# A change to a kernel

A Trainium2 kernel in raw Bass. Each change is traced through the code before it is run; then its result is given, and at the end why.

## The inputs

From the reference program:

~~~python
D_MODEL = 1024
BATCH = 1
SEQ = 256
DEPTH = 2
D_MIX = D_MODEL
D_FF = 2816
NSA_HEADS = 8
NSA_KV_GROUPS = 2
NSA_HEAD_DIM = 64
NSA_GROUP_SIZE = NSA_HEADS // NSA_KV_GROUPS
NSA_OUT = NSA_HEADS * NSA_HEAD_DIM
NSA_KV_DIM = NSA_KV_GROUPS * NSA_HEAD_DIM
CMP_BLOCK = 32
CMP_STRIDE = 16
SLC_BLOCK = 64
SLC_TOPK = 8
WINDOW = 512
Q_BLOCK = 128
POOL_WINDOWS = (2, 4, 8, 16)
POOL_GROUPS = 4
POOL_GROUP_DIM = 64
POOL_DIM = POOL_GROUPS * POOL_GROUP_DIM
GLA_HEADS = 4
GLA_KEY_DIM = 32
GLA_VAL_DIM = 64
GLA_GATE_RANK = 16
GLA_TAU = 16.0
GLA_CHUNK = 64
GLA_QK = GLA_HEADS * GLA_KEY_DIM
GLA_OUT = GLA_HEADS * GLA_VAL_DIM
IN_SPLITS = (NSA_OUT, NSA_KV_DIM, NSA_KV_DIM, NSA_KV_DIM, NSA_KV_DIM, NSA_KV_DIM, NSA_KV_DIM,
             3 * NSA_HEADS, POOL_DIM, GLA_QK, GLA_QK, GLA_OUT, GLA_GATE_RANK, GLA_OUT)
D_IN = NSA_OUT + 6 * NSA_KV_DIM + 3 * NSA_HEADS + POOL_DIM + 2 * GLA_QK + 2 * GLA_OUT + GLA_GATE_RANK
ALPHA = (2.0 * DEPTH) ** 0.25
LN_EPS = 1e-5
def setup_inputs(seed=0):
    out = dict(first_inputs(seed))
    for name, value in second_inputs(seed + 1).items():
        if name != "x":
            out[name + "_2"] = value
    return out
def setup_inputs(seed=0):
    import zlib
    import numpy as np
    out = dict(_drawn_inputs(seed))
    spreads = {}
    factors = {'cmp_pe': 3.684,
     'gla_ba': 3.363,
     'gla_norm_g': 3.501,
     'ada_b_2': 2.834,
     'ln_mix_b_2': 3.331,
     'ln_ffn_g_2': 8.388,
     'ln_ffn_b_2': 9.415,
     'mlstm_conv_b_2': 4.379,
     'mlstm_norm_w_2': 35.122,
     'mlstm_skip_2': 42.294,
     's5_lambda_re_2': 64.0,
     's5_lambda_im_2': 54.36,
     's5_b_re_2': 47.824,
     's5_b_im_2': 63.448,
     's5_c_re_2': 63.232,
     's5_c_im_2': 49.792,
     's5_log_dt_2': 40.752,
     's5_b_glu_2': 23.86,
     'ln_mix_g_2': 3.007}
    for name, (base, spread) in spreads.items():
        noise = np.random.default_rng([zlib.crc32(name.encode()), seed]).standard_normal(out[name].shape)
        drawn = base * np.exp(spread * noise) if base else spread * noise
        out[name] = __import__('jax').numpy.asarray(drawn.astype(out[name].dtype))
    for name, factor in factors.items():
        out[name] = (out[name] * factor).astype(out[name].dtype)
    return out
~~~

## The kernel

This version passes the check below. Parts that the changes do not touch are left out, as marked.

~~~python
from contextlib import ExitStack
import numpy as np
import concourse.bass as bass
from concourse import mybir
F32 = mybir.dt.float32
F32R = mybir.dt.float32r
U32 = mybir.dt.uint32
ALU = mybir.AluOpType
ACT = mybir.ActivationFunctionType
AX_X = mybir.AxisListType.X
P = 128
SEQ = 256
NT = SEQ // P
D = 1024
KD = D // P
DEPTH = 2
D_FF = 2816
CHUNK = 512
# ... lines 19 to 47 left out
SLOT = KD * CHUNK
# ... lines 49 to 81 left out
    at, cols, start = {}, [], 0
    for name, a in parts.items():
        a = np.asarray(a, np.float32)
        at[name] = (start, a.shape[1])
# ... lines 86 to 99 left out
        self.at = {n: i + 1 for i, n in enumerate(self.names)}
        assert len(self.at) == len(self.names)
        self.made = 0
    def inc(self, name, rep=0):
        assert self.at[name] + rep * len(self.names) == self.made + 1, (name, self.names[self.made % len(self.names)])
        self.made += 1
        return self.sem, 1
    def after(self, name, rep=0):
        return self.sem, rep * len(self.names) + self.at[name]
class Panel:
    def __init__(self, slot, landed, over, before):
        self.slot, self.landed, self.over, self.before = slot, landed, over, before
# ... lines 112 to 115 left out
    def take(self, slot=None, dmas=1, over=None):
        if slot is None:
            slot = self.next
            self.next = (slot + 1) % SLOTS
        self.landed[slot][0] += 16 * dmas
        if over is None:
            self.uses[slot] += 1
            over = self.freed[slot], self.uses[slot]
        before, self.over[slot] = self.over[slot], [over, over]
        return Panel(slot, self.landed[slot][0], over, [b for i, b in enumerate(before) if b is not None and b not in before[:i]])
    def take_place(self, place, over):
        slot, at = divmod(place, 2)
        self.landed[slot][at] += 16
        before, self.over[slot][at] = self.over[slot][at], over
# ... lines 130 to 132 left out
        self.place, self.landed, self.before = place, landed, before
# ... lines 134 to 142 left out
HALF = SLOT // 2
# ... lines 144 to 150 left out
def program(nc, A, out, const_at, stages, ctx):
    def sb(name, shape, dt=F32):
        return ctx.enter_context(nc.sbuf_tensor(name, shape, dt))
    def sem(name):
        return ctx.enter_context(nc.semaphore(name))
    psum = ctx.enter_context(nc.psum_tensor("psum", [P, 8, 512], F32))
    n_const = sum(n for _, n in const_at.values())
    consts = sb("consts", [P, n_const])
    def const(name):
        start, n = const_at[name]
        return consts[:, start:start + n]
    ident, ones = const("ident"), const("ones")
# ... lines 163 to 193 left out
    places = (("ring", [P, SLOTS, SLOT]), ("tail", [P, HALF]), ("xT", [P, KD, SEQ]), ("z", [P, NT, D]), ("arena", [P, ARENA]))
    with ExitStack() as named:
        ring, tail, xT, z, arena = (named.enter_context(nc.sbuf_tensor(n, shape, F32)) for n, shape in places)
    ring_r, tail_r, xT_r, z_r, arena_r = (sb(n + "_r", shape, F32R) for n, shape in places)
    class Carve:
        def __init__(self, start=0, end=ARENA, of=None):
            self.at, self.end, self.of = start, end, arena if of is None else of
        def take(self, *dims, parts=P):
            n = int(np.prod(dims))
            v = self.of[0:parts, self.at:self.at + n]
            self.at += n
            assert self.at <= self.end, (self.at, self.end)
            if len(dims) == 1:
                return v
            names = "abcd"[:len(dims)]
            return v.rearrange(f"p ({' '.join(names)}) -> p {' '.join(names)}", **dict(zip(names[1:], dims[1:])))
    cv = Carve()
# ... lines 211 to 286 left out
    mlV = Events(sem("ml_dve"), ["xl0", "lo0", "xl1", "xl2", "lo1"] +
# ... lines 288 to 291 left out
                  "hs00", "hs01", "hs02", "hs03", "yl00", "yl01", "mv1", "hn1", "hs10", "hs11", "yl02", "yl03",
                  "hs12", "hs13", "yl10", "yl11", "wl20", "wl21", "wl30", "wl31", "yl12", "yl13"])
    mlG = Events(sem("ml_pool"), ["zeros"] + [f"y{i}" for i in turned])
    S5_UNITS = 2 * KD
    def s5_pe_order():
        names = []
        for n in range(S5_UNITS + 1):
# ... lines 299 to 304 stand in the diff
                names.append(f"kb{k - 1}")
            if odd:
                names.append(f"ct{k}")
            elif k >= 2:
                names.append(f"y{k - 2}")
        return names + [f"y{KD - 1}"]
    def s5_act_order():
        names = ["bt4", "bt5"]
        for k in range(KD):
            if k + 1 < KD:
                names.append(f"phase{k + 1}")
            names.append(f"ct{k}")
            if k >= 1:
                names.append(f"kc{k - 1}")
            names.append(f"cr{k}")
            names += [f"abs{k + 1}", f"rot{k + 1}"] if k + 1 < KD else ["gelu0", "xh0"]
            if k == 0:
                names += ["bt6", "bt7"]
        return names + [f"kc{KD - 1}"]
    def s5_dve_order():
# ... lines 325 to 337 stand in the diff
                 ["ones", "bias", "up0", "up1", "up2", "gelu1", "xh1", "up3", "sig00", "sig01"] +
                 [f"up{i}" for i in range(4, 8)] + ["sig10", "sig11"])
    s5V = Events(sem("s5_dve"), ["lam_dt", "turn", "b_wide", "b_next", "angle0"] + s5_dve_order())
    s5G = Events(sem("s5_pool"), ["ct_clear"] + [n for k in range(KD) for n in (f"x{2 * k}", f"x{2 * k + 1}", f"c{k}")])
    rg = Ring(ring_freed)
    PN = {}
    def plan_ffn(key):
# ... lines 345 to 350 left out
    for st in stages:
# ... lines 352 to 373 left out
        elif st == "s5":
            for name in "sx":
                PN["s5", "scratch_" + name] = rg.take(dmas=0, over=s5P.after("y7") if name == "x" else s5G.after(f"x{S5_UNITS - 1}"))
            for i in range(4):
                PN["s5", "glu", i] = rg.take(i, over=s5P.after(("gate01", "val01", "gate11", "val11")[i]))
# ... lines 379 to 391 left out
        slot, at = divmod(pn.place, 2)
        n = pn.landed if e is None else e * STRIDE["landed"][slot][at] + pn.landed
        return (ring_landed, half_landed)[at][slot], n
    def place(pn, of=None):
        slot, at = divmod(pn.place, 2)
        return (ring if of is None else of)[:, slot, at * HALF:(at + 1) * HALF]
# ... lines 398 to 416 left out
    def start_sp(sp):
        sp.dma_start(ident, A["consts"][:, 0:P]).then_inc(consts_landed, 16)
# ... lines 419 to 463 left out
    def columns_act(act):
        act.wait_ge(param_cols, 4)
        act.copy(cols_a[:, :], psum[:, 0, 0:120]).then_inc(param_ready, 1)
        act.copy(cols_b[:, :], psum[:, 1, 0:110]).then_inc(param_ready, 1)
        act.copy(lam[:, :], psum[:, 2, 0:96]).then_inc(param_ready, 1)
        act.copy(pe_col[:, :, :], psum[:, 3, 0:4 * CMP_BLOCK].rearrange("p (v j) -> p v j", v=4)).then_inc(param_ready, 1)
# ... lines 470 to 480 left out
    def columns_dve(dve):
        dve.wait_ge(params_landed, NPARAM[0])
        dve.tensor_copy(lam_nat[64:96, :].rearrange("s (g p) -> s g p", g=2),
                        dt_nat[64:96, :].unsqueeze(2).to_broadcast([32, 2, S5_P])).then_inc(param_rows, 1)
    def start_pe(pe):
        pe.wait_ge(consts_landed, 16)
        for _ in range(8):
            pe.matmul(psum[:, 4, 0:P], ident, ident, start=True, stop=True)
# ... lines 489 to 491 left out
    def columns_pe(pe):
        pe.wait_ge(params_landed, NPARAM[0])
        pe.wait_ge(param_rows, 2)
        pe.transpose(psum[:, 0, 0:120], cols_a_nat[0:120, :], ident[0:120, 0:120]).then_inc(param_cols, 1)
        pe.transpose(psum[:, 1, 0:110], cols_b_nat[0:110, :], ident[0:110, 0:110]).then_inc(param_cols, 1)
        pe.transpose(psum[:, 2, 0:96], lam_nat[:, :], ident[0:96, 0:96]).then_inc(param_cols, 1)
        for v in range(4):
            last = pe.transpose(psum[:, 3, v * CMP_BLOCK:(v + 1) * CMP_BLOCK],
                                pe_nat[:, v, :, :].rearrange("j a d -> j (a d)"), ident[0:CMP_BLOCK, 0:CMP_BLOCK])
# ... lines 501 to 514 left out
    def copy_xT_act(act, q, t):
        for b in range(2):
# ... lines 517 to 520 left out
            act.copy(dst, psum[:, i, :].rearrange("p (k n) -> p k n", k=4)).then_inc(xT_ready, 1)
# ... lines 522 to 539 left out
    def split_xT_dve(dve, q, t):
        for b in range(2):
# ... lines 542 to 544 left out
            dve.tensor_tensor(xT_r[:, part[0], part[1]], psum[:, i, :].rearrange("p (k n) -> p k n", k=4),
                              xh[:, t, part[0], :], ALU.subtract).then_inc(xl_ready, 1)
# ... lines 547 to 549 left out
    def split_u_dve(dve, n, t):
        part = slice(t * P, (t + 1) * P)
        dve.wait_ge(xh_ready, NT * n + t + 1)
        dve.tensor_tensor(xT_r[:, :, part], xT[:, :, part], xh[:, t, :, :], ALU.subtract).then_inc(xl_ready, 2)
# ... lines 554 to 702 left out
        def __init__(self, key, tiles=NT, e=None):
# ... lines 704 to 723 left out
        def before(self, g, lag=2):
# ... lines 725 to 747 left out
    def ffn_pe(pe, r):
        key, e, tiles = r.key, r.e, r.tiles
# ... lines 750 to 758 left out
        def half_up(i):
            kind, c, j = half_of(i)
            low = place(PN[key, i], ring_r)
# ... lines 762 to 766 left out
            low = low.rearrange("p (k n) -> p k n", n=w)
# ... lines 768 to 839 left out
        def last_halves():
            q = [q for q in FFN_OF if FFN_OF[q] == r.n][0]
            last = range(FFN_HALVES - UPPERS, FFN_HALVES)
            for t in range(tiles):
                for i in last:
# ... lines 845 to 848 left out
                    low = place(PN[key, i], ring_r).rearrange("p (f n) -> p f n", n=D)
# ... lines 850 to 871 left out
        def half_down(i):
            f0 = half_of(i)[1]
            last_half = i == FFN_HALVES - 1
            low = place(PN[key, i], ring_r)
# ... lines 876 to 880 left out
            low = low.rearrange("p (f n) -> p f n", n=D)
# ... lines 882 to 909 left out
        def mod(c):
# ... lines 911 to 915 left out
            if v in (2, 5):
                row = 4 * l + 2 * (v // 3) + part
                pe.matmul(dst[0:1, :], ones[:, 0:1], ada_acc[:, :], start=True, stop=False)
                pe.matmul(dst[0:1, :], ident[0:8, row:row + 1], ada_gb[:, :], start=False, stop=True).then_inc(mod_done, 1)
# ... lines 920 to 971 left out
        before = PN[r.key, "upper"][i // 2].before if r.e is None and i < UPPERS else []
# ... lines 973 to 978 left out
    def lower_dve(dve, r, i):
        raw, low = place(PN[r.key, i]), place(PN[r.key, i], ring_r)
        dve.wait_ge(upper_ready, r.halves + (i + 1))
        dve.tensor_tensor(low, raw, upper[i % UPPERS], ALU.subtract).then_inc(lower_ready, 1)
# ... lines 983 to 989 left out
        tiles = r.tiles
# ... lines 991 to 1040 left out
    def ffn_dve(dve, step, r):
        tiles = r.tiles
# ... lines 1043 to 1054 left out
        def lower_h(c):
            nf = CHUNKS[c][1] // P
            for t in range(tiles):
                part = slice(4 * c, 4 * c + nf), slice(t * P, (t + 1) * P)
                dve.wait_ge(hT_ready, r.first + (tiles * c + t + 1))
                dve.tensor_tensor(r.hTl[:, part[0], part[1]],
                                  r.banks(c, t)[0][:, 0:nf * P].rearrange("p (f n) -> p f n", f=nf),
                                  r.hT[:, part[0], part[1]], ALU.subtract).then_inc(hL_ready, 1)
        has_mod = r.n is not None and r.n < 4
        for i in range(FFN_HALVES):
# ... lines 1065 to 1090 left out
                    ada(dve, step, r.n, UP_END[i], 0)
                    ada(dve, step, r.n, UP_END[i], 1)
            if r.n == 3 and "s5" in stages and i == UP_HALVES + 4:
                s5_turns_dve(dve, step)
            if r.n == 3 and "s5" in stages and i == UP_HALVES + 6:
                s5_discrete_dve(dve, step)
# ... lines 1097 to 1102 stand in the diff
            if r.last and i == 6:
                named_dve(dve, step)
            if r.last and UP_HALVES + 2 <= i < UP_HALVES + 8:
                summed_dve(dve, i - UP_HALVES - 2)
            if i in (UP_HALVES + 2, UP_HALVES + 3) and tiles == 1 and not r.last:
                gathered_dve(dve, r.e + 1, (i - UP_HALVES - 2,))
            if i in (UP_HALVES + 5, UP_HALVES + 6) and tiles == 1 and not r.last:
                gathered_lower_dve(dve, r.e + 1, (i - UP_HALVES - 5,))
    def ada(dve, step, n, c, j):
# ... lines 1112 to 1117 left out
        sums = ada_acc[:, j * (CHUNK // 2):(j + 1) * (CHUNK // 2)]
        for k in range(KD):
            src = ada_w[:, j, k, :]
            if k == 0:
                ins = dve.tensor_scalar(sums, src, cond[:, k:k + 1], None, ALU.mult)
            else:
                ins = dve.scalar_tensor_tensor(sums, src, cond[:, k:k + 1], sums, ALU.mult, ALU.add)
# ... lines 1125 to 1129 left out
    def mod_out(dve, n, c, sums):
# ... lines 1131 to 1134 left out
        if v in (2, 5):
# ... lines 1136 to 1138 left out
            dve.tensor_scalar(gate_row[0:1, j % 2, :], sums[0:1, :], 1.0, None, ALU.add).then_inc(mod_ready, 1)
        else:
            bias = cols_b[:, l * 48 + a * 4:l * 48 + a * 4 + 4]
            dve.scalar_tensor_tensor(mod_col[:, l, v, part * 4:part * 4 + 4], sums[:, 0:4],
# ... lines 1143 to 1164 left out
    cv = Carve()
# ... lines 1166 to 1199 left out
    cv = Carve(cv.at, of=arena_r)
# ... lines 1201 to 1203 left out
    out_upper = [arena_r[:, out_at + j * HALF:out_at + (j + 1) * HALF].rearrange("p (k n) -> p k n", n=CHUNK) for j in range(3)] + \
                [tail_r[:, :].rearrange("p (k n) -> p k n", n=CHUNK)]
    def out_half(l, j, of=None):
        slot = (ring if of is None else of)[:, PN["mix", l, "out", j // 2].slot, (j % 2) * HALF:(j % 2 + 1) * HALF]
# ... lines 1208 to 1218 left out
    def out_low_dve(dve, l, j):
        dve.wait_ge(*outH.after(f"w{j}", l))
        dve.tensor_tensor(out_half(l, j, ring_r), out_half(l, j), out_upper[j], ALU.subtract).then_inc(*outL.inc(f"w{j}", l))
    def bank(i):
        return psum[:, i, :]
# ... lines 1224 to 1250 left out
    def mix_acc(t):
        first = 0 if t == 0 else 6
        return psum[:, first:first + 2, :].rearrange("p b n -> p (b n)")
    def mix_pe(pe, l, q):
# ... lines 1255 to 1269 left out
        def scores(i):
# ... lines 1271 to 1277 left out
            for j in range(nr):
                for g in range(GROUPS):
                    rows_ = group_rows(g)
# ... lines 1281 to 1308 left out
        def mixed(t, i, ks):
# ... lines 1310 to 1313 left out
            for k in ks:
                high, low = out_upper[2 * i + k // 4][:, k % 4, :], out_half(l, 2 * i + k // 4, ring_r)[:, k % 4, :]
# ... lines 1316 to 1430 left out
        for pair in range(2):
# ... lines 1432 to 1434 left out
            for i in (2 * pair, 2 * pair + 1):
                dst = half(0, pair)[group_rows(i % 2), :]
                mm = pe.matmul(dst[:, P:SEQ], u_sb[:, 1, i * HD:(i + 1) * HD], bands[:, i, SEQ:SEQ + P], start=False, stop=True,
                               skip_group_check=True)
# ... lines 1439 to 1560 left out
    def mix_dve(dve, step, l):
# ... lines 1562 to 1573 left out
        dve.tensor_tensor_scan(gl_b, const("gla_go"), gl_min, 0.0, ALU.mult, ALU.add).then_inc(*mixV.inc("gl_b", l))
# ... lines 1575 to 1594 left out
        for n, (of, first) in enumerate(((5, SEQ), (4, 0), (5, 0))):
# ... lines 1596 to 1664 left out
        dve.tensor_tensor(vblk[:, :, :, :].rearrange("p r g d -> p g r d"),
# ... lines 1666 to 1668 left out
                          .to_broadcast([P, GROUPS, REP, HD]), ALU.mult).then_inc(*mixV.inc("vblk", l))
# ... lines 1670 to 1712 left out
        def low_o(t):
            dve.wait_ge(*mixA.after(f"oT{t}", l))
            dve.tensor_tensor(xT_r[:, 0:REP, t * P:(t + 1) * P], bank(1 + 2 * t).rearrange("p (r n) -> p r n", r=REP),
                              xh[:, t, 0:REP, :], ALU.subtract).then_inc(*mixedL.inc(f"oT{t}", l))
# ... lines 1717 to 1757 left out
    def out_raw(i, j, of=None):
# ... lines 1759 to 1781 left out
    def out_lower_dve(dve, i, j):
        dve.wait_ge(*mlA.after(f"wh{i}{j}"))
        dve.tensor_tensor(out_raw(i, j, ring_r), out_raw(i, j), out_high(i, j), ALU.subtract).then_inc(*mlV.inc(f"wl{i}{j}"))
# ... lines 1785 to 1829 left out
    def ml_half(j, of=None):
# ... lines 1831 to 1841 left out
    def ml_lower_dve(dve, j):
        dve.wait_ge(*mlA.after(f"up{j}"))
        dve.tensor_tensor(ml_half(j, ring_r), ml_half(j), ml_upper[j % 2], ALU.subtract).then_inc(*mlV.inc(f"lo{j}"))
# ... lines 1845 to 1853 left out
    def ml_split_dve(dve, i):
        k, n = ml_part(i)
        dve.wait_ge(*mlA.after(f"xh{i}"))
        dve.tensor_tensor(xT_r[:, k, n], xT[:, k, n], ml_xh[:, k, n], ALU.subtract).then_inc(*mlV.inc(f"xl{i}"))
    def mlstm_pe(pe):
# ... lines 1859 to 1874 left out
        def first_products():
            dst, low = fill_bank("in0"), ml_half(0, ring_r)
# ... lines 1877 to 1894 left out
        for j in range(1, 2 * NP2):
            dst = fill_bank(f"in{j}")
            pe.wait_ge(*mlV.after(f"lo{j}"))
            low = ml_half(j, ring_r)
# ... lines 1899 to 1909 left out
        for which, src in enumerate((xc, xm)[::-1]):
            for ct in range(ML_T):
# ... lines 1912 to 1915 left out
                rows_ = slice(32 * (ct % 4), 32 * (ct % 4 + 1))
# ... lines 1917 to 2098 left out
    def mlstm_dve(dve, step):
# ... lines 2100 to 2103 left out
        def build_bd(buf, w, name):
            dve.tensor_tensor(block_diag(buf),
                              w.unsqueeze(2).to_broadcast([P, ML_T, P // QKV_BLOCK, QKV_BLOCK]),
                              const("blk4").unsqueeze(1).unsqueeze(3).to_broadcast([P, ML_T, P // QKV_BLOCK, QKV_BLOCK]),
                              ALU.mult).then_inc(*mlV.inc(name))
        for j in range(NP2):
# ... lines 2110 to 2124 left out
            if j == 6:
                for o in range(QKV_BLOCK):
                    ins = dve.tensor_scalar(ml_spread[:, o, :].rearrange("p (n i) -> p n i", i=QKV_BLOCK),
                                            const("blk4").unsqueeze(2).to_broadcast([P, P // QKV_BLOCK, QKV_BLOCK]),
                                            const("lane4")[:, o:o + 1], None, ALU.mult)
# ... lines 2130 to 2134 left out
        for o in range(QKV_BLOCK):
            by_o = qkv_w[:, :, :, o].rearrange("p i t -> p (i t)").unsqueeze(2).to_broadcast([P, 3 * ML_T, 2 * ML_HEADS])
# ... lines 2137 to 2164 left out
        dve.tensor_tensor(gts[:, :, :], bank(7)[:, 0:2 * 2 * ML_HEADS].rearrange("p (t g) -> p t g", t=NT),
                          gate_b[:, :].unsqueeze(1).to_broadcast([P, NT, 2 * ML_HEADS]), ALU.add).then_inc(*mlV.inc("gts"))
# ... lines 2167 to 2170 left out
        dve.scalar_tensor_tensor(logf[:, :, :], gts[:, :, ML_HEADS:], 0.0, logf[:, :, :], ALU.min, ALU.subtract)\
# ... lines 2172 to 2175 left out
        link(dve.tensor_tensor(ml_a[:, :, :], gts[:, :, 0:ML_HEADS], f_ps, ALU.subtract))
        for b in PN["ml", "scratch_s"].before:
            dve.wait_ge(*b)
        for t in range(NT):
            ins = dve.tensor_tensor(diag[:, t, :, :], ident.unsqueeze(1).to_broadcast([P, ML_HEADS, P]),
                                    ml_a[:, t, :].unsqueeze(2).to_broadcast([P, ML_HEADS, P]), ALU.mult)
# ... lines 2182 to 2185 left out
        causal = const("causal")[:, P:2 * P].unsqueeze(1).to_broadcast([P, ML_HEADS, P])
# ... lines 2187 to 2216 left out
        def normalized(t, ins):
# ... lines 2218 to 2223 left out
            for hh in range(ML_HEADS):
                ins = dve.tensor_scalar(hn[:, t, hh * ML_HD:(hh + 1) * ML_HD], bank(VALUE_BANKS[t * ML_HEADS + hh]),
                                        ml_mv[:, t, hh, 0:1], ml_rs[:, t, hh:hh + 1], ALU.subtract, ALU.mult)
# ... lines 2227 to 2264 left out
                own = slice(4 * i, 4 * i + 4), slice(t * P, (t + 1) * P)
                pool.tensor_tensor(xc[:, own[0], own[1]], xc[:, own[0], own[1]], sz[:, own[0], own[1]], ALU.mult)\
                    .then_inc(*mlG.inc(f"y{t}{i}"))
    QUAD = 4
    TURN = 6.2831850
    PAIRS = SEQ // 2
# ... lines 2271 to 2276 stand in the diff
    c_part = cv.take(2, QUAD, 2 * S5_H)
    assert cv.at <= 3 * HALF
    sig = Carve(2 * HALF).take(2 * NT, CHUNK)
    cv = Carve(3 * HALF)
    BT = cv.take(2, 2, KD, P)
    CT = cv.take(2, 3, QUAD, 2 * S5_H)
    h_parts_end = 2 * FT * SEQ
    assert cv.at <= h_parts_end
    cv = Carve(h_parts_end)
    rot_even = cv.take(2, QUAD, PAIRS)
    phase = cv.take(QUAD, PAIRS)
    CT_next = cv.take(2, 3, QUAD, 2 * S5_H)
    glu_ones = Carve(cv.at, of=arena_r).take(P, parts=1)
    assert cv.at + P <= y_end - HALF
    glu_hi = [of.rearrange("p (k n) -> p k n", n=CHUNK) for of in
              (tail_r[:, :], arena_r[:, 3 * HALF:4 * HALF], arena_r[:, 4 * HALF:5 * HALF], arena_r[:, 0:HALF])]
    bias_hi, bias_low = arena_r[0:1, y_end:y_end + HALF], arena_r[0:1, y_end - HALF:y_end]
    y_row = y_sum[:, :, :].rearrange("p t d -> p (t d)")
    b_wide, b_next = (row.rearrange("p (a s g h) -> p a s g h", a=2, s=S5_T, g=2) for row in (y_row, arena[:, y_end:y_end + HALF]))
    z_row = z[:, :, :].rearrange("p t d -> p (t d)")
    b_nat = z_row[:, 0:1024].rearrange("p (a s h) -> p a s h", a=2, s=S5_T)
    whole_first, whole = (psum[:, b, :].rearrange("p (j n) -> p j n", n=PAIRS) for b in (3, 4))
    steps = const("steps").rearrange("p (m i) -> p i m", i=2)[:, 0, :]
    b_t1, b_t2 = [z_row[:, 1024 + 512 * i:1536 + 512 * i].rearrange("p (s h) -> p s h", s=S5_T) for i in range(2)]
    cv = Carve(ada_w_end)
    lam_dt, turn, l_mag, l_sin, l_cos, l_abs, l_kr, l_ki, l_den, l_t1, l_t2, l_mag2, l_lr, l_kr2, l_ki2 = (
        cv.take(S5_T) for _ in range(15))
# ... lines 2304 to 2311 left out
    def s5_discrete_act(act):
        act.wait_ge(*s5V.after("lam_dt"))
        act.activation(l_mag, lam_dt, ACT.Exp).then_inc(*s5A.inc("mag"))
        act.wait_ge(*s5V.after("turn"))
# ... lines 2316 to 2319 left out
        act.activation(l_mag2, lam_dt, ACT.Exp, scale=2.0).then_inc(*s5A.inc("mag2"))
    def s5_turns_dve(dve, step):
# ... lines 2322 to 2325 left out
        dve.tensor_tensor(lam_dt, l_re, l_abs, ALU.mult).then_inc(*s5V.inc("lam_dt"))
        link(dve.scalar_tensor_tensor(l_t1, l_im, 1.0 / (2.0 * np.pi), l_abs, ALU.mult, ALU.mult))
        link(dve.tensor_scalar(l_t2, l_t1, ROUND, ROUND, ALU.add, ALU.subtract))
        dve.tensor_tensor(turn, l_t1, l_t2, ALU.subtract).then_inc(*s5V.inc("turn"))
# ... lines 2330 to 2333 left out
    def s5_discrete_dve(dve, step):
# ... lines 2335 to 2339 left out
        link(dve.tensor_scalar(l_cos, l_lr, 1.0, None, ALU.subtract))
        link(dve.tensor_tensor(l_sin, l_sin, l_mag, ALU.mult))
        for out_, p_, q_, op in ((l_kr, l_re, l_im, ALU.add), (l_ki, l_im, l_re, ALU.subtract)):
# ... lines 2343 to 2346 left out
            else:
                link(dve.tensor_tensor(out_, l_t2, l_t1, ALU.subtract))
            link(dve.tensor_tensor(out_, out_, l_den, ALU.mult))
        for out_, other, op in ((l_kr2, l_ki, ALU.subtract), (l_ki2, l_kr, ALU.add)):
# ... lines 2351 to 2353 left out
    def s5_scale_b_dve(dve, step, piece):
# ... lines 2355 to 2360 left out
        kr, ki = (v.unsqueeze(2).to_broadcast([P, S5_T, S5_H]) for v in ((l_kr, l_ki), (l_kr2, l_ki2))[later])
        own = const("b_own").unsqueeze(1).unsqueeze(3).to_broadcast([P, S5_T, 2, S5_H])
        dve.tensor_tensor(b_t1, kr, b_nat[:, part, :, :], ALU.mult)
        link(dve.tensor_tensor(b_t2, ki, b_nat[:, 1 - part, :, :], ALU.mult))
        link(dve.tensor_tensor(b_t1, b_t1, b_t2, ALU.add if part else ALU.subtract))
        ins = dve.tensor_tensor(wide[:, part, :, :, :], b_t1.unsqueeze(2).to_broadcast([P, S5_T, 2, S5_H]), own, ALU.mult)
        if part == 0:
            link(ins)
        else:
            ins.then_inc(*s5V.inc(("b_wide", "b_next")[later]))
            dve.wait_ge(*s5V.after(("b_wide", "b_next")[later]))
    def s5_states():
        s, xs = (slot_of(PN["s5", name]) for name in ("scratch_s", "scratch_x"))
        return (s.rearrange("p (i a j n) -> p i a j n", i=8, a=2, j=2),
                xs.rearrange("p (i a j n) -> p i a j n", i=2, a=4, j=QUAD))
    def s5_unit(n):
        k, u = divmod(n, 2)
        return k, (rot_even, rot_odd)[k % 2][:, :, 2 * u:2 * u + 2, :], slice(2 * u, 2 * u + 2)
# ... lines 2379 to 2385 stand in the diff
        sp.wait_ge(halves_used, 5 * FFN_HALVES)
        for i, part in enumerate(("re", "im")):
            src = A[f"s5_c_{part}_2"][0].rearrange("(t g) h p -> (g h) t p", g=KD)
            for copy in range(2):
                sp.dma_start(c_nat[:, i, :, copy * S5_P:(copy + 1) * S5_P], src).then_inc(c_landed, 16)
        sp.wait_ge(x_ready, NT * 8)
# ... lines 2392 to 2398 left out
    def s5_pool(pool, step):
        scanned, prods = s5_states()
        pool.wait_ge(halves_used, 5 * FFN_HALVES)
        pool.memset(CT[:, :, :, :, :], 0.0).then_inc(*s5G.inc("ct_clear"))
        for b in PN["s5", "scratch_x"].before:
            pool.wait_ge(*b)
        for n in range(S5_UNITS):
            k, r, j = s5_unit(n)
            pool.wait_ge(*s5V.after(f"scan{n}"))
            if k >= 2 and n % 2 == 0:
                pool.wait_ge(*s5P.after(f"y{k - 2}"))
            pool.tensor_tensor(prods[:, k % 2, 0:2, j, :], scanned[:, n % 8], both(r[:, 0]), ALU.mult)
            pool.tensor_tensor(prods[:, k % 2, 2:4, j, :], scanned[:, n % 8], both(r[:, 1]), ALU.mult).then_inc(*s5G.inc(f"x{n}"))
# ... lines 2412 to 2415 left out
            if k >= 1:
                pool.wait_ge(*s5G.after(f"c{k - 1}"))
# ... lines 2418 to 2420 left out
            pool.tensor_tensor(after[:, 1:3], after[:, 1:3], c_part, ALU.subtract).then_inc(*s5G.inc(f"c{k}"))
    def s5_angles(act, k):
        if k > 0:
            act.wait_ge(*s5A.after(f"rot{k - 1}"))
        for j in range(QUAD):
            turns = turn[:, QUAD * k + j:QUAD * k + j + 1]
# ... lines 2427 to 2429 left out
    def s5_angle_dve(dve, k):
        dve.wait_ge(*s5A.after(f"phase{k}"))
        dve.scalar_tensor_tensor(phase, whole if k > 0 else whole_first, ROUND, phase, ALU.subtract, ALU.subtract)\
           .then_inc(*s5V.inc(f"angle{k}"))
    def s5_rotations(act, k):
        r = (rot_even, rot_odd)[k % 2]
        act.wait_ge(*s5V.after(f"angle{k}"))
        if k >= 2:
            act.wait_ge(*s5V.after(f"w{2 * k - 3}"))
            act.wait_ge(*s5G.after(f"x{2 * k - 3}"))
# ... lines 2440 to 2443 left out
    def s5_copy_b(act, i):
        act.wait_ge(*s5P.after(f"bt{i}"))
        half, which = divmod(i, 4)
        act.copy(BT[:, which // 2, which % 2, 4 * half:4 * half + 4, :], bank(turned_b(i)).rearrange("p (k n) -> p k n", n=P))\
           .then_inc(*s5A.inc(f"bt{i}"))
    def s5_act(act, step):
        def place_c(k):
            act.wait_ge(*s5P.after(f"ct{k}"))
            if k == 0:
                act.wait_ge(*s5G.after("ct_clear"))
            if k >= 2:
                act.wait_ge(*s5P.after(f"y{k - 2}"))
            for g in range(2):
                own = slice(g * S5_P, (g + 1) * S5_P)
                for v, (part, sign) in enumerate(((0, 1.0), (1, -1.0), (0, -1.0))):
                    src = bank(7)[own, part * P:(part + 1) * P].rearrange("p (j g h) -> p j g h", j=QUAD, g=2)
                    ins = act.mul(CT[own, k % 2, v, :, g * S5_H:(g + 1) * S5_H], src[:, :, g, :], sign)
            ins.then_inc(*s5A.inc(f"ct{k}"))
        def scaled_c(k):
            act.wait_ge(*s5A.after(f"ct{k}"))
            for j in range(QUAD):
                ins = act.mul(CT_next[:, k % 2, :, j, :], CT[:, k % 2, :, j, :], l_lr[:, QUAD * k + j:QUAD * k + j + 1])
            ins.then_inc(*s5A.inc(f"cr{k}"))
        def copy_kernel(k):
            act.wait_ge(*s5P.after(f"kb{k}"))
# ... lines 2469 to 2493 left out
        glu_upper_act(act, 3, s5G.after(f"x{S5_UNITS - 1}"))
        gate_sig(act, 0, 0)
        gate_sig(act, 0, 1)
        glu_upper_act(act, 4, s5P.after("gate01"))
        glu_upper_act(act, 5, None)
        glu_upper_act(act, 6, s5P.after("val01"))
        glu_upper_act(act, 7, None)
        gate_sig(act, 1, 0)
    def gelu(act, half):
        k1 = KD // 2 * (half + 1)
        act.wait_ge(*s5V.after(f"y{k1 - 1}"))
# ... lines 2505 to 2508 left out
    def glu_place(i, of):
        pn = PN["s5", "glu", i // 2]
        return of[:, pn.slot, (i % 2) * HALF:(i % 2 + 1) * HALF].rearrange("p (k n) -> p k n", n=CHUNK)
# ... lines 2512 to 2518 left out
    def glu_lower_dve(dve, i):
        dve.wait_ge(*s5A.after(f"up{i}"))
        dve.tensor_tensor(glu_place(i, ring_r), glu_place(i, ring), glu_high(i), ALU.subtract).then_inc(*s5V.inc(f"low{i}"))
    def gate_sig(act, h_, t):
        act.wait_ge(*s5P.after(f"gate{h_}{t}"))
        act.wait_ge(*s5G.after(f"c{KD - 1}"))
        act.activation(sig[:, 2 * h_ + t, :], glu_sum(2 * h_, t), ACT.Sigmoid).then_inc(*s5A.inc(f"sig{h_}{t}"))
    def s5_dve(dve, step):
        scanned, _ = s5_states()
        def skip_u(k):
            dve.wait_ge(*s5P.after(f"y{k}"))
            steps_of = xT[:, k, :].rearrange("p (m i) -> p m i", i=2)
            dve.scalar_tensor_tensor(steps_of, steps_of, col_a("s5_d", k),
# ... lines 2532 to 2567 stand in the diff
            dve.tensor_tensor(xT_r[:, part, :], xT[:, part, :], glu_xh[:, part, :], ALU.subtract).then_inc(*s5V.inc(f"xl{half}"))
        low_x(0)
        skip_u(KD - 2)
        glu_lower_dve(dve, 0)
        skip_u(KD - 1)
        low_x(1)
        glu_lower_dve(dve, 1)
        dve.wait_ge(*s5A.after("bias"))
        dve.tensor_tensor(bias_low, z_row[0:1, :], bias_hi, ALU.subtract).then_inc(*s5V.inc("bias_low"))
# ... lines 2577 to 2583 left out
    def gated_dve(dve, step, h_, t):
# ... lines 2585 to 2591 left out
        dve.wait_ge(*s5P.after(f"val{h_}{t}"))
# ... lines 2593 to 2595 left out
    def s5_turn_b_pe(pe):
        pe.wait_ge(*s5V.after("angle0"))
# ... lines 2598 to 2606 left out
    def turn_b(pe, i):
        half, which = divmod(i, 4)
        for k in range(4):
            s0 = QUAD * (4 * half + k)
            mm = pe.transpose(bank(turned_b(i))[:, k * P:(k + 1) * P],
                              (b_wide, b_next)[which // 2][:, which % 2, s0:s0 + QUAD, :, :].rearrange("p s g h -> p (s g h)"),
                              ident)
        mm.then_inc(*s5P.inc(f"bt{i}"))
# ... lines 2615 to 2617 left out
    def s5_pe(pe):
        _, prods = s5_states()
        x_at = xT[:, :, :].rearrange("p k (m i) -> p k i m", i=2)
        def channels(j):
            return slice(32 * j, 32 * j + 32)
        def outputs(k):
            pe.wait_ge(*s5G.after(f"x{2 * k + 1}"))
            if k < 2:
                pe.wait_ge(*s5A.after("bt7"))
            else:
                pe.wait_ge(*s5V.after(f"y{k - 2}"))
            even, odd = (bank(6 - k % 2)[:, i * PAIRS:(i + 1) * PAIRS] for i in range(2))
            for i, v in enumerate((0, 1, 1, 2)):
                for j in range(QUAD):
                    pe.matmul(even[channels(j), :], CT[:, k % 2, v, j, :], prods[:, k % 2, i, j, :], start=i == 0, stop=i == 3)
            pe.wait_ge(*s5A.after(f"kc{k}"))
            pe.matmul(odd, kernel_0[:, k % 2, :], x_at[:, k, 1, :], start=True, stop=True)
            pe.wait_ge(*s5G.after(f"c{k}"))
            for i, v in enumerate((0, 1, 1, 2)):
                for j in range(QUAD):
                    mm = pe.matmul(odd[channels(j), :], CT_next[:, k % 2, v, j, :], prods[:, k % 2, i, j, :],
                                   start=False, stop=True, skip_group_check=True)
            mm.then_inc(*s5P.inc(f"y{k}"))
        def turn_c(k):
            if k == 0:
                pe.wait_ge(c_landed, 16 * 4)
                pe.wait_ge(*s5V.after("k_zero"))
            elif k == 1:
                pe.wait_ge(*s5A.after("ct0"))
            for i in range(2):
                mm = pe.transpose(bank(7)[:, i * P:(i + 1) * P], c_nat[:, i, k, :], ident)
            mm.then_inc(*s5P.inc(f"ct{k}"))
        def same_step(k):
            pe.wait_ge(*s5A.after(f"ct{k}"))
            if k >= 1:
                pe.wait_ge(*s5A.after(f"kc{k - 1}"))
            for part in range(2):
                for j in range(QUAD):
                    mm = pe.matmul(bank(7)[channels(j), SEQ + 32 * j:SEQ + 32 * j + 32],
                                   b_wide[:, part, QUAD * k + j, :, :].rearrange("p g h -> p (g h)"), CT[:, k % 2, part, j, :],
                                   start=part == 0, stop=part == 1)
# ... lines 2659 to 2666 stand in the diff
                for j in range(2):
                    rows_ = channels(2 * u + j)
                    pe.matmul(driven(n)[:, i, j, :], BT[rows_, 0, i, k, :], x_at[rows_, k, 0, :], start=True, stop=True)
                for j in range(2):
                    rows_ = channels(2 * u + j)
# ... lines 2672 to 2682 stand in the diff
                        pe.wait_ge(*s5A.after(f"bt{i - 2}"))
                    turn_b(pe, i)
            if (odd or n == S5_UNITS) and k >= 1:
                same_step(k - 1)
            if odd:
                turn_c(k)
            elif k >= 2:
                outputs(k - 2)
        def value(p, t, half, x_low, w_low, first=False):
            of = xT_r if x_low else glu_xh
            w = glu_place(2 * p + half, ring_r) if w_low else glu_high(2 * p + half)
            for k in range(KD // 2):
                pe.matmul(glu_sum(p, t), of[:, KD // 2 * half + k, t * P:(t + 1) * P], w[:, k, :],
                          start=first and k == 0, stop=False)
        def biased(p, t):
            h_, is_value = divmod(p, 2)
            c0 = (1 - is_value) * D + h_ * CHUNK
            pe.wait_ge(*s5V.after("bias_low"))
            pe.matmul(glu_sum(p, t), glu_ones, bias_hi[:, c0:c0 + CHUNK], start=False, stop=False)
            pe.matmul(glu_sum(p, t), glu_ones, bias_low[:, c0:c0 + CHUNK], start=False, stop=True)\
              .then_inc(*s5P.inc(f"{('gate', 'val')[is_value]}{h_}{t}"))
        pe.wait_ge(*s5V.after("scan14"))
# ... lines 2705 to 2708 left out
        pe.wait_ge(*s5V.after("xl0"))
# ... lines 2710 to 2712 left out
        pe.wait_ge(*s5V.after("low0"))
# ... lines 2714 to 2718 left out
        pe.wait_ge(*s5V.after("xl1"))
        for t in range(NT):
            value(0, t, 1, True, False)
        pe.wait_ge(*s5V.after("low1"))
# ... lines 2723 to 2725 left out
        for p, tiles in ((1, (0, 1)), (2, (0,)), (3, (0,)), (2, (1,)), (3, (1,))):
            for t in tiles:
# ... lines 2728 to 2731 left out
                for half in range(2):
                    pe.wait_ge(*s5V.after(f"low{2 * p + half}"))
# ... lines 2734 to 2741 left out
    def route_pe(pe, q):
# ... lines 2743 to 2754 left out
        pe.matmul(bank(6)[:, 0:EXPERTS], const("upto"), r_sel[:, 0, :], start=True, stop=True)
        pe.matmul(bank(6)[:, EXPERTS:2 * EXPERTS], ones, r_sel[:, 0, :], start=True, stop=False)
        pe.matmul(bank(6)[:, EXPERTS:2 * EXPERTS], const("upto"), r_sel[:, 1, :], start=False, stop=True)
# ... lines 2758 to 2764 left out
    def route_dve(dve, step):
# ... lines 2766 to 2768 left out
        def largest(values, v, one):
            link(dve.tensor_reduce(v, values, AX_X, ALU.max))
            link(dve.tensor_tensor(r_eq, values, v.to_broadcast(wide), ALU.is_ge))
            link(dve.scalar_tensor_tensor(r_eq, numbers, -float(EXPERTS), r_eq, ALU.add, ALU.mult))
            link(dve.tensor_reduce(r_at, r_eq, AX_X, ALU.min))
            link(dve.scalar_tensor_tensor(one, numbers, -float(EXPERTS), r_at.to_broadcast(wide), ALU.add, ALU.is_equal))
        numbers = const("experts").unsqueeze(1).to_broadcast(wide)
# ... lines 2776 to 2785 left out
        dve.tensor_tensor(r_e, r_v2, r_v1, ALU.subtract).then_inc(routed, 1)
# ... lines 2787 to 2792 left out
        link(dve.tensor_scalar(r_rank[:, :, 0:EXPERTS], r_cum, 1.0, None, ALU.subtract))
# ... lines 2794 to 2800 left out
        dve.tensor_tensor(r_g1, r_one, r_w1.to_broadcast(wide), ALU.mult)
        link(dve.tensor_tensor(r_g2, r_two, r_w2.to_broadcast(wide), ALU.mult))
        dve.tensor_tensor(expert_gate[:, :, :], r_g1, r_g2, ALU.add).then_inc(moe_added, 1)
        dve.wait_ge(moe_added, 1)
    def named_dve(dve, step):
# ... lines 2806 to 2808 left out
        numbers = const("experts").unsqueeze(1).to_broadcast(wide)
        link(dve.scalar_tensor_tensor(r_row, numbers, float(P), r_rank[:, :, 0:EXPERTS], ALU.mult, ALU.add))
        link(dve.memset(r_row[:, :, EXPERTS - 1:EXPERTS], 0.0))
        for i, one in enumerate((r_one, r_two)):
# ... lines 2813 to 2821 left out
    def pick_dve(dve, e):
        slots = const("steps")[:, 0:P]
# ... lines 2824 to 2827 left out
    def spread_dve(dve):
        slots = const("steps")[:, 0:P]
# ... lines 2830 to 2832 left out
    def index_pe(pe, e):
        pe.wait_ge(pick_ready, e + 1)
        for t in range(NT):
            mm = pe.matmul(bank(7)[:, 0:1], pick[:, t, :], const("token")[:, t:t + 1], start=t == 0, stop=t == NT - 1)
# ... lines 2837 to 2869 left out
    def gathered_lower_dve(dve, e, parts=(0, 1)):
        for part in parts:
            ks = slice(4 * part, 4 * part + 4)
            dve.wait_ge(xgh_ready, 2 * e + part + 1)
            dve.tensor_tensor(xgl[:, ks, :], xu[:, ks, :], xg[:, ks, :], ALU.subtract).then_inc(xg_ready, 1)
# ... lines 2875 to 2948 left out
    def last_dve(dve, step):
# ... lines 2950 to 2952 left out
        def added(t, half):
            part = z[:, t, half * 512:(half + 1) * 512]
            dve.wait_ge(last_scattered, NT * half + t + 1)
            link(dve.scalar_tensor_tensor(part, bank((6, 4)[half] + t), late_gate[:, t, EXPERTS:EXPERTS + 1], part,
                                          ALU.mult, ALU.add))
# ... lines 2958 to 2975 left out
        for half in range(2):
            cols = slice(half * 512, (half + 1) * 512)
            dve.wait_ge(half_copied, 2 * EXPERTS + (half + 1))
            dve.tensor_tensor(y_low[:, cols], y_scaled[:, cols], y_part[:, cols], ALU.subtract).then_inc(half_lowered, 1)
# ... lines 2980 to 3070 left out
        for st, earlier, later in zip(stages, [""] + stages, stages[1:] + [""]):
# ... lines 3072 to 3151 left out
        for st, earlier, later in zip(stages, [""] + stages, stages[1:] + [""]):
# ... lines 3153 to 3220 left out
        for st, earlier, later in zip(stages, [""] + stages, stages[1:] + [""]):
# ... lines 3222 to 3279 left out
~~~

## The check

Each version is built for the chip and then run in the instruction-level simulator with its race detector on. The run must end, and the outputs must be finite and agree with the reference within bounds. A version can fail by a data race, a semaphore race, a deadlock, NaN or inf, wrong values, a read of memory that it has not written, or a refusal by the build. The simulator fills memory that was never written with NaN and refuses most reads of bytes that still belong to an earlier tile. The race detector takes semaphore waits and drains, with what follows from them, as order. Queue order serves between TensorE's matmuls and transposes, except in the row-tile case below; on another engine it does not order a compute instruction's write after an earlier compute instruction's read, whatever the distance. It also counts as data races, when nothing orders them, two engines on one PSUM bank and 32-partition quadrant, reads included; two matmuls from different row tiles of one tiling mode into one bank and quadrant; and two Pool instructions in which different Q7 cores both read or both write the same 16 partitions, the cores being counted from each operand's start partition. A wait on an engine's compute instruction covers its earlier compute instructions. Most reads of SBUF or PSUM bytes last written under another tensor's name are refused, padding included.

## Change 1, to the kernel above

~~~diff
--- before.py
+++ after.py
@@ -299,6 +299,8 @@
             k, odd = divmod(n, 2)
             if n < S5_UNITS:
                 names.append(f"bu{n}")
+            if n > 0:
+                names.append(f"sum{n - 1}")
             if n in (0, 2):
                 names += [f"bt{4 + n}", f"bt{5 + n}"]
             if (odd or n == S5_UNITS) and k >= 1:
@@ -325,13 +327,14 @@
         names = ["k_zero"]
         for n in range(S5_UNITS):
             k, odd = divmod(n, 2)
-            names += [f"w{n}", f"in{n}"]
+            names.append(f"w{n}")
             if odd and k + 1 < KD:
                 names.append(f"angle{k + 1}")
-            names.append(f"scan{n}")
+            if n > 0:
+                names.append(f"scan{n - 1}")
             if odd and k >= 2:
                 names.append(f"y{k - 2}")
-        return names + ["xl0", f"y{KD - 2}", "low0", f"y{KD - 1}", "xl1", "low1", "bias_low"] + [f"low{i}" for i in range(2, 8)]
+        return names + [f"scan{S5_UNITS - 1}", "xl0", f"y{KD - 2}", "low0", f"y{KD - 1}", "xl1", "low1", "bias_low"] + [f"low{i}" for i in range(2, 8)]
     s5P = Events(sem("s5_pe"), [f"bt{i}" for i in range(4)] + s5_pe_order() +
                  ["gate00", "gate01", "val00", "val01", "gate10", "val10", "gate11", "val11"])
     s5A = Events(sem("s5_act"), ["dt", "mag", "abs", "cos", "mag2", "phase0", "abs0", "rot0"] + [f"bt{i}" for i in range(4)] + s5_act_order() +
@@ -1097,6 +1100,7 @@
             if r.n == 4 and "s5" in stages and UP_HALVES + 4 <= i < UP_HALVES + 8:
                 s5_scale_b_dve(dve, step, i - UP_HALVES - 4)
             if r.n == 4 and "s5" in stages and i == UP_HALVES + 8:
+                dve.tensor_scalar(minus, ident, -1.0, None, ALU.mult)
                 s5_angle_dve(dve, 0)
             if i == 4 * 4 and tiles == 1 and not r.last:
                 index_dve(dve, r.e + 1)
@@ -2271,6 +2275,8 @@
     rot_odd = Carve().take(2, QUAD, PAIRS)
     glu_xh = Carve(HALF, of=arena_r).take(KD, SEQ)
     c_nat = Carve(HALF).take(2, KD, P)
+    by_sin = Carve(HALF // 2).take(2, 2, 2, PAIRS)
+    minus = const("gla_keep")
     cv = Carve(2 * HALF)
     by_cos = cv.take(2, 2, 2, PAIRS)
     kernel_0 = cv.take(2, P)
@@ -2379,7 +2385,9 @@
     def both(r):
         return r.unsqueeze(1).to_broadcast([P, 2, 2, PAIRS])
     def driven(n):
-        return psum[:, 2 * (n % 2):2 * (n % 2) + 2, 0:SEQ].rearrange("p j (a n) -> p a j n", a=2)
+        return psum[:, 0:2, 0:SEQ].rearrange("p j (a n) -> p a j n", a=2)
+    def added(n):
+        return psum[:, 2 + n % 2, :].rearrange("p (a n) -> p a n", a=2)
     def lam_of(v, k, n):
         return v[:, QUAD * k:QUAD * (k + 1)].unsqueeze(1).unsqueeze(3).to_broadcast([P, n, QUAD, 2 * S5_H])
     def s5_sp(sp):
@@ -2532,36 +2540,36 @@
                                      bank(6 - k % 2)[:, 0:SEQ].rearrange("p (i m) -> p m i", i=2),
                                      ALU.mult, ALU.add)\
                .then_inc(*s5V.inc(f"y{k}"))
+        def scan(n):
+            dve.wait_ge(*s5P.after(f"sum{n}"))
+            if n >= 8:
+                dve.wait_ge(*s5G.after(f"x{n - 8}"))
+            for jj in range(2):
+                state = 2 * n + jj
+                mag = l_mag2[:, state:state + 1].to_broadcast([P, PAIRS])
+                for i in range(2):
+                    ins = dve.tensor_tensor_scan(scanned[:, n % 8, i, jj, :], mag, added(n)[:, 1 - i, jj * PAIRS:(jj + 1) * PAIRS], 0.0, ALU.mult, ALU.add)
+            ins.then_inc(*s5V.inc(f"scan{n}"))
         for b in PN["s5", "scratch_s"].before:
             dve.wait_ge(*b)
         dve.wait_ge(*s5A.after("bt3"))
         dve.memset(bank(7)[:, SEQ:SEQ + P], 0.0).then_inc(*s5V.inc("k_zero"))
         for n in range(S5_UNITS):
             (k, r, _), bu = s5_unit(n), driven(n)
-            cosines = by_cos[:, n % 2]
             dve.wait_ge(*s5P.after(f"bu{n}"))
             if n % 2 == 0:
                 dve.wait_ge(*s5A.after(f"rot{k}"))
             if n >= 2:
-                dve.wait_ge(*s5V.after(f"in{n - 2}"))
-            dve.tensor_tensor(cosines, bu, both(r[:, 0]), ALU.mult)
-            dve.tensor_tensor(bu, bu, both(r[:, 1]), ALU.mult).then_inc(*s5V.inc(f"w{n}"))
-            dve.wait_ge(*s5V.after(f"w{n}"))
-            dve.tensor_tensor(bu[:, 1], cosines[:, 0], bu[:, 1], ALU.add)
-            dve.tensor_tensor(bu[:, 0], cosines[:, 1], bu[:, 0], ALU.subtract).then_inc(*s5V.inc(f"in{n}"))
+                dve.wait_ge(*s5P.after(f"sum{n - 2}"))
+            dve.tensor_tensor(by_cos[:, n % 2], bu, both(r[:, 0]), ALU.mult)
+            dve.tensor_tensor(by_sin[:, n % 2], bu, both(r[:, 1]), ALU.mult).then_inc(*s5V.inc(f"w{n}"))
             if n % 2 and k + 1 < KD:
                 s5_angle_dve(dve, k + 1)
-            dve.wait_ge(*s5V.after(f"in{n}"))
-            if n >= 8:
-                dve.wait_ge(*s5G.after(f"x{n - 8}"))
-            for jj in range(2):
-                state = QUAD * k + 2 * (n % 2) + jj
-                mag = l_mag2[:, state:state + 1].to_broadcast([P, PAIRS])
-                for i in range(2):
-                    ins = dve.tensor_tensor_scan(scanned[:, n % 8, i, jj, :], mag, bu[:, 1 - i, jj, :], 0.0, ALU.mult, ALU.add)
-            ins.then_inc(*s5V.inc(f"scan{n}"))
+            if n > 0:
+                scan(n - 1)
             if n % 2 and k >= 2:
                 skip_u(k - 2)
+        scan(S5_UNITS - 1)
         def low_x(half):
             part = slice(KD // 2 * half, KD // 2 * (half + 1))
             dve.wait_ge(*s5A.after(f"xh{half}"))
@@ -2659,8 +2667,8 @@
             mm.then_inc(*s5P.inc(f"kb{k}"))
         def inputs(n):
             k, u = divmod(n, 2)
-            if n >= 2:
-                pe.wait_ge(*s5V.after(f"scan{n - 2}"))
+            if n >= 1:
+                pe.wait_ge(*s5V.after(f"w{n - 1}"))
             if n == KD:
                 pe.wait_ge(*s5A.after("bt7"))
             for i in range(2):
@@ -2672,11 +2680,22 @@
                     mm = pe.matmul(driven(n)[:, i, j, 1:PAIRS], BT[rows_, 1, i, k, :], x_at[rows_, k, 1, 0:PAIRS - 1],
                                    start=False, stop=True, skip_group_check=True)
             mm.then_inc(*s5P.inc(f"bu{n}"))
+        def sums(n):
+            pe.wait_ge(*s5V.after(f"w{n}"))
+            if n >= 2:
+                pe.wait_ge(*s5V.after(f"scan{n - 2}"))
+            for a in range(2):
+                cosines, sines = (of.rearrange("p j n -> p (j n)") for of in (by_cos[:, n % 2, 1 - a], by_sin[:, n % 2, a]))
+                pe.matmul(added(n)[:, a, :], ident, cosines, start=True, stop=False)
+                mm = pe.matmul(added(n)[:, a, :], ident if a else minus, sines, start=False, stop=True)
+            mm.then_inc(*s5P.inc(f"sum{n}"))
         pe.wait_ge(*s5A.after("bt3"))
         for n in range(S5_UNITS + 1):
             k, odd = divmod(n, 2)
             if n < S5_UNITS:
                 inputs(n)
+            if n > 0:
+                sums(n - 1)
             if n in (0, 2):
                 for i in (4 + n, 5 + n):
                     if n == 2:
~~~

### Trace

1. The diff, in order.
 - `s5_pe_order`: `sum{n-1}` added after `bu{n}`.
 - `s5_dve_order`: `in{n}` dropped, `scan{n-1}` moved one trip later, `scan15` appended.
 - FFN 4: DVE writes `minus` before `s5_angle_dve(dve, 0)`.
 - Carves: `by_sin` in `arena`, and `minus` over `const("gla_keep")`.
 - `driven(n)`: now always banks 0 and 1. New `added(n)`: bank 2 + n%2.
 - `s5_dve`: the in-place combination is gone; `scan(n)` reads `added(n)`.
 - `inputs(n)`: waits `w{n-1}` in place of `scan{n-2}`.
 - New `sums(n)`: four fp32 matmuls against `ident` or `minus`.

2. Event order, PE. The loop issues `inputs(n)`, `sums(n-1)`, bt, `same_step`, `turn_c` or `outputs`. The names give bu, sum, bt, kb, ct or y. At n=0: bu0, bt4, bt5. At n=7: bu7, sum6, kb2, ct3. At n=16: sum15, kb7, y6, then y7. These agree.

3. Event order, DVE. n=0: w0. n=1: w1, angle1, scan0. n=5: w5, angle3, scan4, y0. n=15: w15, scan14, y5 (k+1 = 8, so no angle). Then scan15, xl0, y6. The code issues the same, so the assertion in `inc` holds on the printed lines. Hidden lines that might still name `in{n}` cannot be checked.

4. Space for `by_sin`. HALF = 8·512/2 = 2048. `rot_odd` takes 2·4·128 = 1024 elements, 0 to 1024. `by_sin` takes 2·2·2·128 = 1024, from 1024 to 2048. `c_nat` and `glu_xh` start at 2048, and `by_cos` at 4096. No printed carve overlaps `by_sin` during the loop.

5. Does `by_sin` collide with the old FFN contents? That region lies below `h_parts_end` = 11264. The first write is w0, after `bu0`. PE had issued the FFN matmuls before bu0, and the wait covers them. DVE's own earlier reads in `lower_h` increment `hL_ready`; the PE side that consumes it is left out, but `by_cos` occupies the same kind of FFN region and is first written in the same event. At the end, `glu_hi[3]` is `arena_r[:, 0:HALF]`, over `by_sin`. Its write, `glu_upper_act(act, 3, s5G.after("x15"))`, follows x15, which waits scan15, which waits sum15, the last reader. Names: `by_sin` is written and read under `arena` only.

6. `minus`. Written by DVE before angle0. PE waits `s5V.after("angle0")` in `s5_turn_b_pe`, and a wait covers earlier instructions, so the PE read is ordered. `tensor_scalar(..., -1.0, None, ALU.mult)` has the form already used for `gate_row`. Width of `gla_keep` must be 128 to match `ident`; its definition is left out. Its other readers are left out too; the name belongs to the mix stages, and the write comes in the fifth FFN, just before s5. No printed line reads it later.

7. Race on the scratch? `w{n}` rewrites `by_cos[n%2]` and `by_sin[n%2]`, last read by sum{n-2}. For n>=2 the line `dve.wait_ge(*s5P.after(f"sum{n - 2}"))` orders that. sum{n-2} itself waited w{n-2}, so the write after write is ordered as well. PE reads both after `pe.wait_ge(*s5V.after(f"w{n}"))`.

8. Race on banks 0 and 1? w{n-1} holds both DVE reads of `bu`, and inputs(n) waits it. Row tiles matter here: formerly bank 2u+j always belonged to row tile 2u+j. Now bank j receives row tile j for even n and 2+j for odd n. Could bu0 and bu1 collide in bank 0 as different row tiles? inputs(1) waits w0, and w0 waited bu0. So bu0 has completed before bu1 begins, and the same chain holds through bu15.

9. Banks 2 and 3. sum n writes bank 2+n%2 after `scan{n-2}`, the previous reader of that bank. At n=0 and 1 there is no scan wait. Bank 3 was `whole_first`, read by angle0; that is earlier than w1 on DVE and covered by it. bt4 to bt7 cannot sit there: the old bu1 wrote banks 2 and 3 with no wait on bt4. `whole` is bank 4. While PE writes added(n), DVE may scan added(n-1), which is the other bank.

10. GLU sums. PE waits `scan14` before its first products. Formerly that freed banks 0 and 1. The last reader of those banks is now w15, issued before scan14, so the wait still covers it. Work after `xl0` follows scan15 and so covers banks 2 and 3. `sig` (from 4096, over `by_cos`) waits c7, after x15, hence after sum15.

11. Arithmetic. Old: in[1] = cos[0] + sin[1]; in[0] = cos[1] − sin[0]. New a=1: `by_cos[.., 0]` with ident plus `by_sin[.., 1]` with ident. a=0: `by_cos[.., 1]` with ident plus `by_sin[.., 0]` with `minus`. Same. Flattening gives j·128+n, and the scan reads `jj * PAIRS`. state = 2n+jj equals 4k+2(n%2)+jj. The operands are fp32 in SBUF, the output 2·256 fp32 = one bank. Does a=1's `start=True` harm a=0? The Trainium skill's PSUM page says it clears the bits of the bank, not data, and group a=0 is already finished.

12. Removed DVE waits on `w{n}` and `in{n}` guarded in-place dependences that no longer exist. `scanned[n%8]` is still guarded by x{n-8}, which waited scan{n-8}. Rotation k waits w{2k-3}, now containing both reads of r, and x{2k-3}.

13. Deadlock? DVE trip 5: w5 needs bu5 (needs w4) and sum3 (PE trip 4, needs w3, scan1). scan4 needs sum4, issued by PE right after bu5, needing w4 and scan2. y0 needs PE trip 4: x3 needs scan3, done in DVE trip 4. rot3, wanted at trip 6, needs angle3 (trip 5, before scan4), x3, and ACT work through ct2, issued in PE trip 5. Tail: sum15 needs w15 and scan13; scan15 needs sum15 and x7; y7 needs x15 and V y5 (trip 15). No cycle on printed lines; Pool's waits before `c{k}` are partly left out.

14. Weighing. No printed line yields a fault. The riskiest new access is sharing banks 0 and 1 among row tiles, closed by `pe.wait_ge(*s5V.after(f"w{n - 1}"))`. The reuse of `gla_keep` is the remaining unseen point. The forecast is that the version passes.

Verdict before the run: it passes the check (chance of passing: 84 in 100).

### Result

The version passed the check. It also gave the right result on a Trainium2 chip.

## Why change 1 passed

A near version failed with a data race:

~~~text
PsumBankConflict: PSUM bank conflict (core 0): PE WRITE(psum) and the earlier PE WRITE(psum) both use PSUM bank 0, partitions 0-31, and nothing orders them: the earlier instruction is PE instruction #6975 and engine PE is only synchronized with PE instructions through #6974. PSUM collision: two Tensor Engine matmuls from different row tiles (stationary operands at SBUF partitions 0 and 32, tiling mode 32x128) write the same PSUM bank quadrant (partitions 0-127 and 0-127) without ordering. The PE array runs different row tiles of one tiling mode concurrently; on trn2 this is NRT error 1004 (PSUM_COLLISION) at 4 or more fp32 columns per matmul and silently wrong sums at 1-2 columns.
[cut]
~~~

From that version to this one:

~~~diff
--- before.py
+++ after.py
@@ -2386,5 +2386,5 @@
         return r.unsqueeze(1).to_broadcast([P, 2, 2, PAIRS])
     def driven(n):
-        return psum[:, n % 2, :].rearrange("p (j a n) -> p a j n", j=2, a=2)
+        return psum[:, 0:2, 0:SEQ].rearrange("p j (a n) -> p a j n", a=2)
     def added(n):
         return psum[:, 2 + n % 2, :].rearrange("p (a n) -> p a n", a=2)
@@ -2668,6 +2668,6 @@
         def inputs(n):
             k, u = divmod(n, 2)
-            if n >= 2:
-                pe.wait_ge(*s5V.after(f"w{n - 2}"))
+            if n >= 1:
+                pe.wait_ge(*s5V.after(f"w{n - 1}"))
             if n == KD:
                 pe.wait_ge(*s5A.after("bt7"))
@@ -2675,6 +2675,5 @@
                 for j in range(2):
                     rows_ = channels(2 * u + j)
-                    pe.matmul(driven(n)[:, i, j, :], BT[rows_, 0, i, k, :], x_at[rows_, k, 0, :],
-                              start=i == 0 and j == 0, stop=True, skip_group_check=True)
+                    pe.matmul(driven(n)[:, i, j, :], BT[rows_, 0, i, k, :], x_at[rows_, k, 0, :], start=True, stop=True)
                 for j in range(2):
                     rows_ = channels(2 * u + j)
~~~

The easiest place to break was the bank placement of the `inputs(n)` matmuls, which contract over only 32 rows at `channels(2 * u + j)`. The two `j` of one unit are therefore different row tiles. The rule comes from the message and the Trainium skill's PSUM page: two row tiles of one tiling mode may not write one bank and quadrant unordered, and the PE queue does not order them.

In the near version, `psum[:, n % 2, :]` put both `j` of a unit into one bank. The message fits an even unit: bank 0, stationary operands at partitions 0 and 32. That the pair is `j=0` and `j=1` of one unit is likely; the message gives only instruction #6975 and the earlier sync point #6974.

In this version `psum[:, 0:2, 0:SEQ]` gives each `j` its own bank, so within a unit a bank sees one row tile. The next unit reuses the bank with another row tile (0, then 2, in bank 0), so order across units is needed. `pe.wait_ge(*s5V.after(f"w{n - 1}"))` supplies it, since `w{n-1}` follows DVE's wait on `bu{n-1}`. The same wait covers DVE's reads of both banks. The new layout without that wait was not run.

The trace in hindsight. Step 8 decided it: it gave the row tiles per bank and the chain `bu{n-1}`, `w{n-1}`, `bu{n}`. One false step: 13, "y0 needs PE trip 4: x3 needs scan3, done in DVE trip 4". `outputs(0)` waits `x1`, which needs `scan1`, issued in DVE trip 2; no cycle either way. Step 12 also overstates: the removed wait on `in{n-2}` guarded the reuse of `by_cos[:, n % 2]`, not an in-place dependence; that hazard remains, and the wait on `sum{n-2}` of step 7 now covers it. Step 5 partly rests on left-out lines (`hL_ready` consumer, `glu_high`), as do step 6 (width and other readers of `gla_keep`), step 9 (`turned_b`) and step 13 (Pool waits). The pass settles the width of `minus` and leftover `in{n}` names for the simulator; the chip's right result is a separate run.

To carry over. When matmuls with 32-row operands are moved between PSUM banks, list the row tile of every write to each bank and quadrant, within a unit and across successive units, and require a semaphore chain or an explicit drain between any two of one tiling mode whose row tiles differ.
